# Per-tile hand-off from the norms to the matmuls, earlier start of the FFN gate projection, and a two-part store of the final outputs

A Trainium2 kernel in raw Bass, reviewed for correctness before it was run.

## The reference

~~~python
import math
import jax, jax.numpy as jnp
from jax import lax
import numpy as np
D_MODEL = 1024
BATCH = 1
SEQ = 512
DEPTH = 1
DEC_BATCH = 1
DEC_SEQ = 64
PAST_LEN = 512
CHUNK = 64
N_META = 16
QBLOCK = 128
EPS = 1e-6
D_SSM = 2 * D_MODEL
SSM_HEAD_DIM = 64
SSM_HEADS = D_SSM // SSM_HEAD_DIM
SSM_GROUPS = 8
SSM_HPG = SSM_HEADS // SSM_GROUPS
D_STATE = 128
CONV_W = 4
D_CONV = D_SSM + 2 * SSM_GROUPS * D_STATE
ATTN_HEADS = 16
ATTN_HEAD_DIM = 64
D_ATTN = ATTN_HEADS * ATTN_HEAD_DIM
D_FF = 2816
OFF_XBC = D_SSM
OFF_DT = OFF_XBC + D_CONV
OFF_Q = OFF_DT + SSM_HEADS
OFF_K = OFF_Q + D_ATTN
OFF_V = OFF_K + D_ATTN
OFF_F = OFF_V + D_ATTN
OFF_GS = OFF_F + ATTN_HEADS
OFF_GA = OFF_GS + D_MODEL
D_IN_PROJ = OFF_GA + D_MODEL
kernel_name = 'fox_ssd_gated_hybrid_stream'
def rmsnorm(x, g):
    xf = x.astype(jnp.float32)
    y = xf * lax.rsqrt(jnp.mean(xf * xf, axis=-1, keepdims=True) + EPS)
    return (y * g.astype(jnp.float32)).astype(x.dtype)
def swiglu(x, w_in, w_out):
    a, b = jnp.split(x @ w_in, 2, axis=-1)
    return (jax.nn.silu(a) * b) @ w_out
def pad_time(a, front, back):
    cfg = [(0, 0)] * a.ndim
    cfg[1] = (front, back)
    return jnp.pad(a, cfg)
def causal_conv(xbc, hist, w, b):
    L = xbc.shape[1]
    xp = jnp.concatenate([hist.astype(xbc.dtype), xbc], axis=1)
    out = b + w[0] * xp[:, 0:L]
    for j in range(1, CONV_W):
        out = out + w[j] * xp[:, j:j + L]
    return jax.nn.silu(out), xp[:, -(CONV_W - 1):]
def ssd_chunked(x, dt, a, bmat, cmat, init):
    b, L = x.shape[:2]
    nc = L // CHUNK
    xd = (x * dt[..., None]).reshape(b, nc, CHUNK, SSM_GROUPS, SSM_HPG, SSM_HEAD_DIM)
    adt = (a * dt).reshape(b, nc, CHUNK, SSM_GROUPS, SSM_HPG)
    a_cs = jnp.cumsum(jnp.moveaxis(adt, 2, -1), axis=-1)
    bc = bmat.reshape(b, nc, CHUNK, SSM_GROUPS, D_STATE)
    cc = cmat.reshape(b, nc, CHUNK, SSM_GROUPS, D_STATE)
    seg = a_cs[..., :, None] - a_cs[..., None, :]
    causal = jnp.tril(jnp.ones((CHUNK, CHUNK), bool))
    ldec = jnp.exp(jnp.where(causal, seg, -jnp.inf))
    cb = jnp.einsum('bclgn,bcsgn->bcgls', cc, bc)
    y_diag = jnp.einsum('bcgls,bcgrls,bcsgrp->bclgrp', cb, ldec, xd)
    decay_st = jnp.exp(a_cs[..., -1:] - a_cs)
    st = jnp.einsum('bcsgn,bcgrs,bcsgrp->bcgrpn', bc, decay_st, xd)
    chunk_dec = jnp.exp(a_cs[..., -1])
    def step(carry, inp):
        s_c, d_c = inp
        return carry * d_c[..., None, None] + s_c, carry
    init_g = init.astype(jnp.float32).reshape(b, SSM_GROUPS, SSM_HPG, SSM_HEAD_DIM, D_STATE)
    final, prev = lax.scan(step, init_g, (jnp.moveaxis(st, 1, 0), jnp.moveaxis(chunk_dec, 1, 0)))
    prev = jnp.moveaxis(prev, 0, 1)
    y_off = jnp.einsum('bclgn,bcgrpn,bcgrl->bclgrp', cc, prev, jnp.exp(a_cs))
    y = (y_diag + y_off).reshape(b, L, SSM_HEADS, SSM_HEAD_DIM)
    return y, final.reshape(b, SSM_HEADS, SSM_HEAD_DIM, D_STATE)
def ssm_branch(z, xbc, dt_raw, conv_hist, ssm_init, front, back, lw):
    b, L = z.shape[:2]
    f32 = jnp.float32
    xbc, conv_state = causal_conv(xbc, conv_hist, lw['conv_w'], lw['conv_b'])
    xs, bm, cm = jnp.split(xbc, [D_SSM, D_SSM + SSM_GROUPS * D_STATE], axis=-1)
    xs = xs.reshape(b, L, SSM_HEADS, SSM_HEAD_DIM).astype(f32)
    bm = bm.reshape(b, L, SSM_GROUPS, D_STATE).astype(f32)
    cm = cm.reshape(b, L, SSM_GROUPS, D_STATE).astype(f32)
    dt = jax.nn.softplus(dt_raw.astype(f32) + lw['dt_bias'].astype(f32))
    a = -jnp.exp(lw['a_log'].astype(f32))
    y, final = ssd_chunked(pad_time(xs, front, back), pad_time(dt, front, back), a,
                           pad_time(bm, front, back), pad_time(cm, front, back), ssm_init)
    y = y[:, front:front + L] + lw['d_skip'].astype(f32)[:, None] * xs
    y = y.reshape(b, L, D_SSM) * jax.nn.silu(z.astype(f32))
    yg = y.reshape(b, L, SSM_GROUPS, D_SSM // SSM_GROUPS)
    yg = yg * lax.rsqrt(jnp.mean(yg * yg, axis=-1, keepdims=True) + EPS)
    y = yg.reshape(b, L, D_SSM) * lw['ssm_norm'].astype(f32)
    return y.astype(z.dtype), conv_state, final.astype(z.dtype)
def fox_attend(q, k, v, cq, ck, q_pos, k_pos):
    b, Lq = q.shape[:2]
    nb = -(-Lq // QBLOCK)
    pad = nb * QBLOCK - Lq
    qb = jnp.moveaxis(pad_time(q, 0, pad).reshape(b, nb, QBLOCK, ATTN_HEADS, ATTN_HEAD_DIM), 1, 0)
    cqb = jnp.moveaxis(pad_time(cq, 0, pad).reshape(b, nb, QBLOCK, ATTN_HEADS), 1, 0)
    pb = jnp.pad(q_pos, (0, pad), mode='edge').reshape(nb, QBLOCK)
    ckh = jnp.moveaxis(ck, 1, 2)
    scale = ATTN_HEAD_DIM ** -0.5
    def block(args):
        qi, cqi, pi = args
        s = jnp.einsum('bqhd,bkhd->bhqk', qi, k, preferred_element_type=jnp.float32) * scale
        s = s + jnp.moveaxis(cqi, 1, 2)[..., None] - ckh[:, :, None, :]
        s = jnp.where(k_pos[None, :] <= pi[:, None], s, -jnp.inf)
        p = jax.nn.softmax(s, axis=-1)
        return jnp.einsum('bhqk,bkhd->bqhd', p.astype(v.dtype), v)
    out = lax.map(block, (qb, cqb, pb))
    return jnp.moveaxis(out, 0, 1).reshape(b, nb * QBLOCK, ATTN_HEADS, ATTN_HEAD_DIM)[:, :Lq]
def pre_mix(h, lw):
    h = h + 0.5 * swiglu(rmsnorm(h, lw['norm_ffn1']), lw['ffn1_w_in'], lw['ffn1_w_out'])
    return h, rmsnorm(h, lw['norm_mix'])
def split_kvf(p, f_bias):
    b, L = p.shape[:2]
    k, v, f = jnp.split(p, [D_ATTN, 2 * D_ATTN], axis=-1)
    logf = jax.nn.log_sigmoid(f.astype(jnp.float32) + f_bias.astype(jnp.float32))
    return (k.reshape(b, L, ATTN_HEADS, ATTN_HEAD_DIM), v.reshape(b, L, ATTN_HEADS, ATTN_HEAD_DIM), logf)
def empty_history(b, dtype):
    return (jnp.zeros((b, CONV_W - 1, D_CONV), dtype),
            jnp.zeros((b, SSM_HEADS, SSM_HEAD_DIM, D_STATE), jnp.float32),
            jnp.zeros((b, 0, ATTN_HEADS, ATTN_HEAD_DIM), dtype),
            jnp.zeros((b, 0, ATTN_HEADS, ATTN_HEAD_DIM), dtype),
            jnp.zeros((b, 0, ATTN_HEADS), jnp.float32))
def layer(h, lw, conv_hist, ssm_init, k_pre, v_pre, logf_pre, front, back):
    b, L = h.shape[:2]
    h, u = pre_mix(h, lw)
    proj = u @ lw['w_in']
    z, xbc, dt_raw, q, kvf, g_ssm, g_attn = jnp.split(proj, [OFF_XBC, OFF_DT, OFF_Q, OFF_K, OFF_GS, OFF_GA], axis=-1)
    k, v, logf = split_kvf(kvf, lw['f_bias'])
    q = q.reshape(b, L, ATTN_HEADS, ATTN_HEAD_DIM)
    o_ssm, conv_state, ssm_state = ssm_branch(z, xbc, dt_raw, conv_hist, ssm_init, front, back, lw)
    P = k_pre.shape[1]
    k_all = jnp.concatenate([k_pre.astype(k.dtype), k], axis=1)
    v_all = jnp.concatenate([v_pre.astype(v.dtype), v], axis=1)
    c_all = jnp.cumsum(jnp.concatenate([logf_pre.astype(jnp.float32), logf], axis=1), axis=1)
    o_attn = fox_attend(q, k_all, v_all, c_all[:, P:], c_all, P + jnp.arange(L), jnp.arange(P + L))
    merged = (jax.nn.sigmoid(g_ssm) * (o_ssm @ lw['w_br_ssm'])
              + jax.nn.sigmoid(g_attn) * (o_attn.reshape(b, L, D_ATTN) @ lw['w_br_attn']))
    h = h + merged @ lw['w_out']
    h = h + 0.5 * swiglu(rmsnorm(h, lw['norm_ffn2']), lw['ffn2_w_in'], lw['ffn2_w_out'])
    return h, k, v, logf, ssm_state, conv_state
def setup_inputs(seed: int = 0) -> dict:
    key = jax.random.key(seed)
    ks = jax.random.split(key, 27)
    f32 = jnp.float32
    def nrm(k, shape, scale=1.0):
        return jax.random.normal(k, shape, f32) * scale
    def gain(k, shape):
        return 1.0 + 0.02 * jax.random.normal(k, shape, f32)
    dt0 = jnp.exp(jax.random.uniform(ks[15], (DEPTH, SSM_HEADS), f32, math.log(1e-3), math.log(1e-1)))
    return {
        'x_prompt': nrm(ks[0], (BATCH, SEQ, D_MODEL)),
        'x_sample': nrm(ks[1], (DEC_BATCH, DEC_SEQ, D_MODEL)),
        'cache_k': nrm(ks[2], (DEPTH, DEC_BATCH, PAST_LEN, ATTN_HEADS, ATTN_HEAD_DIM)),
        'cache_v': nrm(ks[3], (DEPTH, DEC_BATCH, PAST_LEN, ATTN_HEADS, ATTN_HEAD_DIM)),
        'cache_logf': jax.nn.log_sigmoid(2.0 + nrm(ks[4], (DEPTH, DEC_BATCH, PAST_LEN, ATTN_HEADS))),
        'state_ssm': nrm(ks[5], (DEPTH, DEC_BATCH, SSM_HEADS, SSM_HEAD_DIM, D_STATE), 0.5),
        'state_conv': nrm(ks[6], (DEPTH, DEC_BATCH, CONV_W - 1, D_CONV)),
        'meta_tokens': nrm(ks[7], (N_META, D_MODEL)),
        'norm_ffn1': gain(ks[8], (DEPTH, D_MODEL)),
        'ffn1_w_in': nrm(ks[9], (DEPTH, D_MODEL, 2 * D_FF), D_MODEL ** -0.5),
        'ffn1_w_out': nrm(ks[10], (DEPTH, D_FF, D_MODEL), D_FF ** -0.5),
        'norm_mix': gain(ks[11], (DEPTH, D_MODEL)),
        'w_in': nrm(ks[12], (DEPTH, D_MODEL, D_IN_PROJ), D_MODEL ** -0.5),
        'conv_w': nrm(ks[13], (DEPTH, CONV_W, D_CONV), CONV_W ** -0.5),
        'conv_b': nrm(ks[14], (DEPTH, D_CONV), 0.02),
        'dt_bias': dt0 + jnp.log(-jnp.expm1(-dt0)),
        'a_log': jnp.log(jax.random.uniform(ks[16], (DEPTH, SSM_HEADS), f32, 1.0, 16.0)),
        'd_skip': gain(ks[17], (DEPTH, SSM_HEADS)),
        'f_bias': jax.random.uniform(ks[18], (DEPTH, ATTN_HEADS), f32, 0.5, 3.0),
        'ssm_norm': gain(ks[19], (DEPTH, D_SSM)),
        'w_br_ssm': nrm(ks[20], (DEPTH, D_SSM, D_MODEL), D_SSM ** -0.5),
        'w_br_attn': nrm(ks[21], (DEPTH, D_ATTN, D_MODEL), D_ATTN ** -0.5),
        'w_out': nrm(ks[22], (DEPTH, D_MODEL, D_MODEL), D_MODEL ** -0.5),
        'norm_ffn2': gain(ks[23], (DEPTH, D_MODEL)),
        'ffn2_w_in': nrm(ks[24], (DEPTH, D_MODEL, 2 * D_FF), D_MODEL ** -0.5),
        'ffn2_w_out': nrm(ks[25], (DEPTH, D_FF, D_MODEL), D_FF ** -0.5),
        'norm_final': gain(ks[26], (D_MODEL,)),
    }
def reference(x_prompt, x_sample, cache_k, cache_v, cache_logf, state_ssm, state_conv, meta_tokens,
              norm_ffn1, ffn1_w_in, ffn1_w_out, norm_mix, w_in, conv_w, conv_b, dt_bias, a_log, d_skip,
              f_bias, ssm_norm, w_br_ssm, w_br_attn, w_out, norm_ffn2, ffn2_w_in, ffn2_w_out, norm_final):
    bp = x_prompt.shape[0]
    bs = x_sample.shape[0]
    hp = jnp.concatenate([jnp.broadcast_to(meta_tokens[None].astype(x_prompt.dtype), (bp, N_META, D_MODEL)), x_prompt], axis=1)
    hs = x_sample
    meta_h = meta_tokens[None]
    st_p = []
    st_s = []
    for l in range(DEPTH):
        lw = {'norm_ffn1': norm_ffn1[l], 'ffn1_w_in': ffn1_w_in[l], 'ffn1_w_out': ffn1_w_out[l],
              'norm_mix': norm_mix[l], 'w_in': w_in[l], 'conv_w': conv_w[l], 'conv_b': conv_b[l],
              'dt_bias': dt_bias[l], 'a_log': a_log[l], 'd_skip': d_skip[l], 'f_bias': f_bias[l],
              'ssm_norm': ssm_norm[l], 'w_br_ssm': w_br_ssm[l], 'w_br_attn': w_br_attn[l], 'w_out': w_out[l],
              'norm_ffn2': norm_ffn2[l], 'ffn2_w_in': ffn2_w_in[l], 'ffn2_w_out': ffn2_w_out[l]}
        hp, kp, vp, lfp, sp, cp = layer(hp, lw, *empty_history(bp, hp.dtype), (-hp.shape[1]) % CHUNK, 0)
        st_p.append((kp, vp, lfp, sp, cp))
        _, u_m = pre_mix(meta_h, lw)
        k_m, v_m, lf_m = split_kvf(u_m @ lw['w_in'][:, OFF_K:OFF_GS], lw['f_bias'])
        k_pre = jnp.concatenate([jnp.broadcast_to(k_m, (bs,) + k_m.shape[1:]).astype(cache_k.dtype), cache_k[l]], axis=1)
        v_pre = jnp.concatenate([jnp.broadcast_to(v_m, (bs,) + v_m.shape[1:]).astype(cache_v.dtype), cache_v[l]], axis=1)
        lf_pre = jnp.concatenate([jnp.broadcast_to(lf_m, (bs,) + lf_m.shape[1:]), cache_logf[l].astype(jnp.float32)], axis=1)
        hs, ks_, vs_, lfs, ss, cs = layer(hs, lw, state_conv[l], state_ssm[l], k_pre, v_pre, lf_pre, 0, (-hs.shape[1]) % CHUNK)
        st_s.append((ks_, vs_, lfs, ss, cs))
        if l + 1 < DEPTH:
            meta_h = layer(meta_h, lw, *empty_history(1, meta_h.dtype), (-N_META) % CHUNK, 0)[0]
    y_prompt = rmsnorm(hp[:, N_META:], norm_final)
    y_sample = rmsnorm(hs, norm_final)
    k_prompt = jnp.stack([s[0] for s in st_p])
    v_prompt = jnp.stack([s[1] for s in st_p])
    logf_prompt = jnp.stack([s[2] for s in st_p])
    ssm_prompt = jnp.stack([s[3] for s in st_p])
    conv_prompt = jnp.stack([s[4] for s in st_p])
    k_sample = jnp.stack([s[0] for s in st_s])
    v_sample = jnp.stack([s[1] for s in st_s])
    logf_sample = jnp.stack([s[2] for s in st_s])
    ssm_sample = jnp.stack([s[3] for s in st_s])
    conv_sample = jnp.stack([s[4] for s in st_s])
    return (y_prompt, y_sample, k_prompt, v_prompt, logf_prompt, ssm_prompt, conv_prompt,
            k_sample, v_sample, logf_sample, ssm_sample, conv_sample)
_drawn_inputs = setup_inputs
def setup_inputs(seed=0):
    import zlib
    import numpy as np
    out = dict(_drawn_inputs(seed))
    spreads = {}
    factors = {'cache_logf': 42.04,
     'norm_ffn1': 4.837,
     'd_skip': 200.0,
     'ssm_norm': 33.457,
     'norm_ffn2': 21.722,
     'norm_final': 21.925,
     'cache_k': 8.0,
     'cache_v': 6.876}
    for name, (base, spread) in spreads.items():
        noise = np.random.default_rng([zlib.crc32(name.encode()), seed]).standard_normal(out[name].shape)
        drawn = base * np.exp(spread * noise) if base else spread * noise
        out[name] = __import__('jax').numpy.asarray(drawn.astype(out[name].dtype))
    for name, factor in factors.items():
        out[name] = (out[name] * factor).astype(out[name].dtype)
    return out
~~~

## The kernel before

This version passed the check below.

Parts that the change does not touch are left out, as marked.

~~~python
from contextlib import ExitStack, contextmanager
import concourse.bass as bass
from concourse import mybir
F32 = mybir.dt.float32
F32R = mybir.dt.float32r
BF16 = mybir.dt.bfloat16
ALU = mybir.AluOpType
ACT = mybir.ActivationFunctionType
AX = mybir.AxisListType
P = 128
D = 1024
SAMPLE = 64
META = 16
SEQ = 512
PROMPT = META + SEQ
TOK = SAMPLE + PROMPT
PAST = 512
KT = D // P
FF = 2816
HEADS = 16
HD = 64
SSM_HEADS = 32
GROUPS = 8
NSTATE = 128
D_SSM = 2048
D_CONV = 4096
OFF_XBC = D_SSM
OFF_DT = OFF_XBC + D_CONV
OFF_Q = OFF_DT + SSM_HEADS
OFF_K = OFF_Q + D
OFF_V = OFF_K + D
OFF_F = OFF_V + D
OFF_GS = OFF_F + HEADS
OFF_GA = OFF_GS + D
EPS = 1e-6
NEG = -1e30
SCALE = float(HD) ** -0.5
TILES = 5
ROWS = [128, 128, 128, 128, TOK - 512]
HALF = TOK // 2
BANK = 512
PC_CONVW, PC_CONVB, PC_NORM, PC_SSMN, PC_STATE, PC_END = 0, 128, 160, 192, 208, 304
NORM_FFN1, NORM_MIX, NORM_FFN2, NORM_FINAL = range(4)
CS_ = 3
CP_ = CS_ + SAMPLE + 3
CW = CP_ + PROMPT
CO = CW - 3
CHUNKS = [(0, 64), (64, 128), (128, 256), (256, 384), (384, 512), (512, TOK)]
THIRDS = [(0, 8), (8, 8), (16, 6)]
# ... lines 50 to 78 left out
PRIMED = 2
MID = ["z", "x", "bc", "z", "x", "bc", "v", "q0", "q1", "k"]
MID_SLOT = [1, 0] * 5
OUTS = {"z": TILES, "v": TILES, "x": 2, "bc": 2, "q0": 1, "q1": 1, "k": 2}
MID_OUTS = sum(OUTS[k] for k in MID)
OUT_AT = [sum(OUTS[k] for k in MID[:n]) for n in range(len(MID))]
MID_PER = [10, 5, 5, MID_OUTS, MID_OUTS, 0]
JOBS = 4 * TILES
STAGES = JOBS + 2
# ... lines 88 to 94 left out
QUARTERS = {1: [(0, 0), (0, 2), (0, 3), (0, 5)], 2: [(0, 3), (0, 6), (1, 1), (1, 3)], TILES: [(0, 2), (1, 2), (2, 2), (3, 2)]}
# ... lines 96 to 147 left out
FIRST_STEPS = [("rows", 0, 0)] + first_pieces(0)
SSD_STEPS = ssd_window([3, 4, 5], 0) + ssd_window([6, 7, 8, 9], 1)
LOOP_STEPS = SSD_STEPS + heads_window()
LAST_STEPS = SSD_STEPS + [("enter",), ("cache",)] + [("half", h) for h in range(2 * STAGES)] + [("leave",)]
# ... lines 152 to 166 left out
def fox_ssd_hybrid_kernel(nc, x_prompt, x_sample, cache_k, cache_v, cache_logf, state_ssm, state_conv,
# ... lines 168 to 173 left out
    with ctx:
        def sb(name, shape, dt=F32, scope=ctx):
            return scope.enter_context(nc.sbuf_tensor(name, shape, dt))
        def sem(name):
            return ctx.enter_context(nc.semaphore(name))
        h_spill = nc.dram_tensor("h_spill", [P, KT * TOK], F32).ap()
        oa_spill = nc.dram_tensor("oa_spill", [KT, P, TOK], F32).ap()
        os_spill = nc.dram_tensor("os_spill", [2 * KT, P, TOK], F32).ap()
        acs_rows = nc.dram_tensor("acs_rows", [SSM_HEADS, TOK], F32).ap()
        bias0_rows = nc.dram_tensor("bias0_rows", [HEADS, 2, PAST + P], F32).ap()
        biasp_rows = nc.dram_tensor("biasp_rows", [HEADS, PROMPT], F32).ap()
# ... lines 185 to 199 left out
        ps = ctx.enter_context(nc.psum_tensor("ps", [P, 8 * BANK], F32))
# ... lines 201 to 327 left out
        X_MIX = KT + FF // P + KT
# ... lines 329 to 460 left out
        def _(pool):
# ... lines 462 to 468 left out
            for half in range(2):
# ... lines 470 to 506 left out
                pool.memset(scanm[32:48, 64:65], 0.0).then_inc(consts, 1)
            pool.wait_ge(x_ready, X_MIX)
            pool.dma_start(h_spill, F1["h"][:, :, :].rearrange("p k t -> p (k t)")).then_inc(h_out, 16)
            pool.wait_ge(h_out, 16)
# ... lines 511 to 535 left out
            def mid(now, steps):
                for step in flat(steps):
                    i, kind, g = now, step[0], step[1] if len(step) > 1 else 0
                    if kind == "lin" and MID[g] == "z":
# ... lines 540 to 545 left out
                        link(pool.tensor_scalar(zt[0:m, b, :], zt[0:m, b, :], 1.0, None, ALU.add))
                        pool.tensor_tensor(zs[0:m, g, t, :], zt[0:m, b, :], zr[0:m, b, :], ALU.mult).then_inc(z_used, 1)
                    elif kind == "lin" and MID[g] == "x" and step[2] == 0:
                        i, g = now + step[3], g // 3
# ... lines 550 to 557 left out
                    elif kind == "s1":
                        t = step[2]
                        m, b, hs, tau = ROWS[t], (t + g) % 2, i * 8 + 4 * g, PRIMED + 5 * g + t
                        xv = xbt[0:m, b, 0:256].rearrange("p (h c) -> p h c", h=4)
                        pool.wait_ge(xb_ready, i * 10 + (tau + 1))
                        pool.wait_ge(yd_ready, i * 10 + (tau - 1))
                        pool.wait_ge(y_used, i * 10 + (tau - 1))
# ... lines 565 to 574 left out
            with looped(pool, 3, [chain], [2 * TILES]) as i:
                mid(i, LOOP_STEPS)
            mid(3, LAST_STEPS)
            pool.wait_ge(heads_left, 5)
            n = X_MIX
            for src, t0 in ((oa_spill, 0), (os_spill, 0), (os_spill, KT)):
                with looped(pool, 4, [], []) as i:
                    for b in range(2):
                        pool.wait_ge(x_ready, i * 2 + (n + b - 1))
                        settle()
                        pool.dma_start(G2["full"][:, b, :], src[bass.ds(i * 2 + (t0 + b), 1)].rearrange("o p t -> p (o t)"))\
                            .then_inc(stage_in[b], 16)
                n += KT
            pool.wait_ge(x_ready, n + KT)
            pool.dma_start(G2["h"][:, :, :].rearrange("p k t -> p (k t)"), h_spill).then_inc(h_back, 16)
            pool.wait_ge(fin_ready, KT)
            pool.dma_start(y_sample[0], ytok[0:64, 0, :]).then_inc(y_out, 16)
            pool.dma_start(y_prompt[0, 0:48], ytok[80:128, 0, :]).then_inc(y_out, 16)
            pool.dma_start(y_prompt[0, 48:432].rearrange("(t p) c -> p t c", p=P), ytok[:, 1:4, :]).then_inc(y_out, 16)
            pool.dma_start(y_prompt[0, 432:512], ytok[0:80, 4, :]).then_inc(y_out, 16)
            pool.wait_ge(y_out, 64)
        @block.scalar
        def _(act):
            st = Stream()
            chain, full, sq, rinvs, summed = Count(), Count(), Count(), Count(), Count()
            xhi = Count()
            for s in (sq_done, dec_ready, cst_ready, xb_ready, yT_ready, sto_ready, oT_ready):
                act.sem_inc(s, PRIMED)
            def link(ins):
                ins.then_inc(ach, 1)
                act.wait_ge(ach, chain.up())
            def split(slot, free_at, cols=256):
                act.wait_ge(raw_ready[slot], split_uses(slot))
                act.wait_ge(lin_out, free_at)
                act.activation(wh[:, slot, :, 0:cols], raw[:, slot, :, 0:cols], ACT.Copy).then_inc(hi_ready, 1)
            def split_quarter(slot, c, free_at, cols):
                if c == 0:
                    act.wait_ge(raw_ready[slot], split_uses(slot))
                    act.wait_ge(lin_out, free_at)
                k = slice(2 * c, 2 * c + 2)
                act.activation(wh[:, slot, k, 0:cols], raw[:, slot, k, 0:cols], ACT.Copy).then_inc(hi_ready if c == 3 else hi_part, 1)
            def split_uses(slot):
                st.uses[slot].up()
                u = st.uses[slot]
                return u.n * 32 if u.i is None or u.per == 0 else u.i * (32 * u.per) + u.n * 32
            def norm(dst):
# ... lines 621 to 626 left out
                act.wait_ge(rinv_ready, rinvs.up())
                act.activation(G["rs"][:, :], G["rs"][:, :], ACT.Sqrt).then_inc(rs_ready, 1)
                if dst is None:
                    return
                with looped(act, KT // 2, [full], [2]) as i:
                    for b in range(2):
                        act.wait_ge(full_ready, full(1))
                        act.activation(dst[:, bass.ds(i * 2 + b, 1), :], G["full"][:, b:b + 1, :], ACT.Copy).then_inc(xhi_ready, 1)
                        full.up()
            def ffn(slots, last=False):
                for t0, nt in THIRDS:
                    with looped(act, nt // 2, st.all() + [full], [2, 1, 1, 4, 0, 0, 2]) as i:
                        for n, s in enumerate(slots):
                            split(1 - s, st.out())
                            st.duo.up()
                            act.wait_ge(lin_out, st.out.up(2))
                            act.wait_ge(full_ready, full())
                            act.activation(in_halves(G["act"][:, :]), halves(4 * n), ACT.Silu).then_inc(gated, 1)
                            act.wait_ge(full_ready, full(1))
                            act.activation(G["xbh"][:, bass.ds(i * 2 + n, 1), :], G["full"][:, n:n + 1, :], ACT.Copy)\
                                .then_inc(xhi_ready, 1)
# ... lines 648 to 658 left out
            G = F1
# ... lines 660 to 663 left out
            act.wait_ge(par_T, 1)
            act.activation(par[:, :], bank(7, PC_END), ACT.Copy).then_inc(par_ready, 1)
            act.wait_ge(par_ready, 1)
            act.mul(parh[:, :], par[:, 0:PC_NORM], 0.5).then_inc(par_ready, 1)
            for f in range(KT):
                act.wait_ge(lin_out, f + 1)
# ... lines 670 to 672 left out
            ffn((0, 1))
            act.wait_ge(dve_free, PRIMED + 3 * KT)
            act.wait_ge(x_ready, KT + FF // P)
            norm(xah)
            split(1, st.out())
# ... lines 678 to 716 left out
            def mid(now, steps):
                for step in flat(steps):
# ... lines 719 to 776 left out
                    elif kind == "cst":
# ... lines 778 to 780 left out
                        else:
                            act.wait_ge(yT_out, i * 32 + 16)
                        act.activation(cst[:, :, :], bank(6, 1024, 3).rearrange("p (k c) -> p k c", k=2), ACT.Copy).then_inc(cst_ready, 1)
                    elif kind == "s1":
                        t = step[2]
                        m, b, tau = ROWS[t], (t + g) % 2, 5 * g + t
                        act.wait_ge(xb_T, i * 10 + (tau + 1))
                        act.wait_ge(st_ready, i * 10 + (PRIMED + tau - 1))
                        act.activation(xbt[0:m, b, :], bank(4, 384, m), ACT.Copy).then_inc(xb_ready, 1)
                        act.wait_ge(seg_ready, i * 10 + (PRIMED + tau + 1))
                        act.activation(eb[0:m, :, 0:m], eb[0:m, :, 0:m], ACT.Exp).then_inc(e_ready, 1)
                    elif kind == "s2":
                        t = step[2]
                        m, tau = ROWS[t], 5 * g + t
                        act.wait_ge(yg_ready, i * 10 + (PRIMED + tau + 1))
                        act.wait_ge(sq_done, i * 10 + (PRIMED + tau))
                        act.activation(junk[0:m, :], yg[0:m, t, :], ACT.Square, accum_out=ssq[0:m, t:t + 1]).then_inc(sq_done, 1)
                    elif kind == "s3":
                        act.wait_ge(rv_ready, i * 2 + (g + 1))
                        act.activation(ssq[:, 0:4], ssq[:, 0:4], ACT.Sqrt)
                        act.activation(ssq[0:80, 4:5], ssq[0:80, 4:5], ACT.Sqrt).then_inc(rt_ready, 1)
                        for j, b in enumerate((6, 4)):
# ... lines 803 to 805 left out
                            act.activation(yT[:, j, :], bank(b, TOK), ACT.Copy,
                                           scale=par[:, bass.ds(i * 4 + (PC_SSMN + 2 * g + j), 1)]).then_inc(yT_ready, 1)
                    elif kind == "s4":
                        act.wait_ge(sf_T, i * 2 + (PRIMED + g + 1))
                        if g:
                            act.wait_ge(sto_out, i * 64 + 32)
                        act.activation(sto[:, :, :].rearrange("p a b -> p (a b)"), bank(6, 512), ACT.Copy).then_inc(sto_ready, 1)
                    elif kind == "enter":
                        act.wait_ge(ssd_left, i + 1)
# ... lines 815 to 823 left out
                    elif kind == "leave":
                        for p in range(2):
                            act.wait_ge(o_T, i * 2 + (p + 1))
                            act.activation(oT[:, p, :], bank(4 + 2 * p, TOK), ACT.Copy).then_inc(oT_ready, 1)
            mid(0, FIRST_STEPS)
            with looped(act, 3, st.all() + [chain], MID_PER + [0]) as i:
                mid(i, LOOP_STEPS)
            mid(3, LAST_STEPS)
            G = G2
            stage = [Count(), Count()]
            def x_upper(dst, k, b):
                u = stage[b]
                u.up()
                act.wait_ge(stage_in[b], u.n * 16 if u.i is None else u.i * (16 * u.per) + u.n * 16)
                act.activation(dst[:, bass.ds(k, 1), :], G["full"][:, b:b + 1, :], ACT.Copy).then_inc(xhi_ready, 1)
            act.wait_ge(heads_left, 5)
# ... lines 840 to 851 left out
            for part, dst in enumerate((xah, G["xbh"], xah, None)):
# ... lines 853 to 855 left out
                with looped(act, 2, st.all() + stage, [2, 1, 1, 4, 0, 4] + [2 * loads, 2 * loads]) as i:
                    for n, s in enumerate((1, 0)):
                        split(1 - s, st.out())
                        st.duo.up()
                        for u in range(2):
# ... lines 861 to 865 left out
                            elif dst is not None:
                                act.wait_ge(dve_free, PRIMED + 3 * KT + st.dve())
                                act.activation(dst[:, bass.ds(m, 1), :], G["h"][:, bass.ds(m, 1), :], ACT.Copy).then_inc(xhi_ready, 1)
            act.wait_ge(dve_free, PRIMED + 7 * KT)
            act.wait_ge(x_ready, X_MIX + 4 * KT)
            norm(xah)
            ffn((1, 0), last=True)
            act.wait_ge(dve_free, PRIMED + 7 * KT + 3 * KT)
            norm(None)
            for f in range(KT):
                act.wait_ge(fin_T, PRIMED + f + 1)
                pv = bank(2 * (f % 4), TILES * P).rearrange("p (t c) -> p t c", t=TILES)
                act.activation(ytok[:, 0:4, f * P:(f + 1) * P], pv[:, 0:4, :], ACT.Copy)
                act.activation(ytok[0:80, 4, f * P:(f + 1) * P], pv[0:80, 4, :], ACT.Copy).then_inc(fin_ready, 1)
        @block.vector
        def _(dve):
# ... lines 882 to 885 left out
            def link(ins):
                ins.then_inc(dch, 1)
                dve.wait_ge(dch, chain.up())
            def split(slot, cols=256):
                dve.wait_ge(hi_ready, nsplit.up())
                dve.tensor_tensor(wl[:, slot, :, 0:cols], raw[:, slot, :, 0:cols], wh[:, slot, :, 0:cols].bitcast(F32), ALU.subtract)\
                    .then_inc(split_done, 1)
            def split_quarter(slot, c, cols):
                if c < 3:
                    dve.wait_ge(hi_part, hparts.up())
                else:
                    dve.wait_ge(hi_ready, nsplit.up())
                k = slice(2 * c, 2 * c + 2)
                ins = dve.tensor_tensor(wl[:, slot, k, 0:cols], raw[:, slot, k, 0:cols], wh[:, slot, k, 0:cols].bitcast(F32), ALU.subtract)
                if c == 3:
                    ins.then_inc(split_done, 1)
            def x_lower(dst, k, src, hi):
                dve.wait_ge(xhi_ready, xhi.up())
                dve.tensor_tensor(dst[:, bass.ds(k, 1), :], src, hi[:, bass.ds(k, 1), :].bitcast(F32), ALU.subtract)\
                    .then_inc(x_ready, 1)
            def norm(which, split_it=True):
                dve.wait_ge(sq_summed, summed.up(KT))
                link(dve.tensor_scalar(in_halves(G["rs"][:, :]), halves(0), 1.0 / D, EPS, ALU.mult, ALU.add))
                dve.reciprocal(G["rs"][:, :], G["rs"][:, :]).then_inc(rinv_ready, 1)
                dve.wait_ge(rs_ready, roots.up())
                with looped(dve, KT // 2, [full, xhi], [2, 2 * split_it]) as i:
                    for b in range(2):
                        k = i * 2 + b
                        if not split_it:
                            dve.wait_ge(fin_T, i * 2 + (PRIMED + b - 1))
                        dve.scalar_tensor_tensor(out=G["full"][:, b, :], in0=G["h"][:, bass.ds(k, 1), :].rearrange("p o t -> p (o t)"),
                                                 scalar=par[:, bass.ds(i * 2 + (PC_NORM + KT * which + b), 1)],
                                                 in1=G["rs"][:, :], op0=ALU.mult, op1=ALU.mult).then_inc(full_ready, 1)
                        full.up()
                        if split_it:
                            dve.wait_ge(full_ready, full())
                            x_lower(xal, k, G["full"][:, b:b + 1, :], xah)
            def add_to_h(m, b, again):
                dve.wait_ge(lin_out, st.out.up())
                if again:
                    dve.wait_ge(dve_free, st.dve(PRIMED + 1 - KT))
                hm = in_halves(G["h"][:, bass.ds(m, 1), :].rearrange("p o t -> p (o t)"))
                dve.scalar_tensor_tensor(out=hm, in0=halves(b), scalar=0.5, in1=hm, op0=ALU.mult, op1=ALU.add)\
                    .then_inc(dve_free, 1)
                st.dve.up()
            def ffn(slots, last=False):
                for t0, nt in THIRDS:
                    with looped(dve, nt // 2, st.all() + [full, xhi, nsplit, hid], [2, 1, 1, 4, 0, 0, 2, 2, 2, 2]) as i:
                        for n, s in enumerate(slots):
                            split(1 - s)
                            st.duo.up()
                            st.uses[s].up()
                            st.out.up(2)
                            dve.wait_ge(gated, hid.up())
                            dve.tensor_tensor(in_halves(G["full"][:, n, :]), in_halves(G["act"][:, :]), halves(4 * n + 2), ALU.mult)\
                                .then_inc(full_ready, 1)
                            full.up()
                            dve.wait_ge(full_ready, full())
                            x_lower(G["xbl"], i * 2 + n, G["full"][:, n:n + 1, :], G["xbh"])
                    if last and t0 + nt == FF // P:
                        for n, s in enumerate(slots * 2):
                            if n < 3:
                                split(1 - s)
                            for u in range(2):
                                add_to_h(2 * n + u, 2 * ((2 * n + u) % 4), True)
                        return
                    with looped(dve, 2, st.all() + [nsplit], [2, 1, 1, 4, 0, 4, 2]) as i:
                        for n, s in enumerate(slots):
                            split(1 - s)
# ... lines 955 to 960 left out
            G = F1
            split(0)
            norm(NORM_FFN1)
            ffn((0, 1))
            dve.wait_ge(dve_free, PRIMED + 3 * KT)
            norm(NORM_MIX)
            split(1)
# ... lines 968 to 984 left out
            dve.memset(tstack[96:128, SAMPLE:P], 0.0)
            dve.tensor_tensor(tstack[64:96, :], tdec[:, :], tx[0:32, :], ALU.mult).then_inc(t_dve, 1)
            link(dve.tensor_copy(tcm[:, :], tsum[32:48, 0:SAMPLE + META]))
            dve.wait_ge(t_pe, 1)
# ... lines 989 to 993 left out
            dve.tensor_scalar(nb0[:, 1, PAST + SAMPLE:], tsum[32:48, SAMPLE:P], -1.0, None, ALU.mult)
            dve.tensor_scalar(nbp[:, :], tsum[32:48, SAMPLE:], -1.0, None, ALU.mult).then_inc(t_dve, 1)
            def heads4(ap, m):
                return ap.unsqueeze(2).to_broadcast([m, 4, HD])
            def by_head(ap):
                return ap.rearrange("p (h c) -> p h c", h=4)
            def stage(i, n):
                k = n - 2
                if k >= 0:
# ... lines 1003 to 1006 left out
                    dve.tensor_scalar(otok[0:m, t, HD * hh:HD * hh + HD], bank(7, HD, m, at=256),
                                      rinv[0:m, k % 4:k % 4 + 1], None, ALU.mult).then_inc(o_ready, 1)
                if n < JOBS:
                    hh, t = n // 5, n % 5
# ... lines 1011 to 1016 left out
                    dve.scalar_tensor_tensor(out=scores(t), in0=bank(4, w, m, at=BANK - before), scalar=SCALE, in1=bs,
                                             op0=ALU.mult, op1=ALU.add).then_inc(s_free, 1)
                    dve.wait_ge(s_free, i * JOBS + (PRIMED + n + 1))
                    dve.tensor_reduce(mx[0:m, n % 4:n % 4 + 1], scores(t), AX.X, ALU.max, negate=True).then_inc(mx_ready, 1)
            def mid(now, steps):
                for step in flat(steps):
# ... lines 1023 to 1047 left out
                    elif kind == "s1":
# ... lines 1049 to 1059 left out
                        dve.wait_ge(cb_ready, i * 10 + (tau + 1))
                        dve.tensor_tensor(cbm[0:m, 0:m], bank(5, m, m), mask01[0:m, min(t, 1), 0:m], ALU.mult).then_inc(cbm_ready, 1)
                        dve.wait_ge(cbm_ready, i * 10 + (PRIMED + tau + 1))
                        dve.wait_ge(e_ready, i * 10 + (tau + 1))
                        dve.wait_ge(yd_ready, i * 10 + (PRIMED + tau - 1))
                        dve.tensor_tensor(mb[0:m, tau % 2, :, 0:m], eb[0:m, :, 0:m],
                                          cbm[0:m, 0:m].unsqueeze(1).to_broadcast([m, 4, m]), ALU.mult).then_inc(m_ready, 1)
                    elif kind == "s2":
                        t = step[2]
                        m, tau = ROWS[t], 5 * g + t
                        dve.wait_ge(st_ready, i * 10 + (PRIMED + tau + 1))
                        if t == 0:
                            dve.wait_ge(dec_ready, i * 2 + (PRIMED + g + 1))
                            dve.wait_ge(sini_ready, i * 2 + (g + 1))
                            dve.wait_ge(sf_T, i * 2 + (g + PRIMED))
# ... lines 1075 to 1098 left out
                        dve.scalar_tensor_tensor(out=yg[0:m, t, :], in0=y1[0:m, :], scalar=0.5, in1=zs[0:m, g, t, :],
                                                 op0=ALU.mult, op1=ALU.mult).then_inc(yg_ready, 1)
                    elif kind == "s3":
                        dve.wait_ge(sq_done, i * 10 + (PRIMED + 5 * g + 5))
                        parts = (ssq[:, 0:4], ssq[0:80, 4:5])
                        for a in parts:
# ... lines 1105 to 1121 left out
            G = G2
# ... lines 1123 to 1129 left out
            for part, (hi, lo) in enumerate(((xah, xal), (G["xbh"], G["xbl"]), (xah, xal), (None, None))):
                if part == 3:
                    dve.wait_ge(h_back, 16)
                with looped(dve, 2, [nsplit, xhi, st.out, st.dve, chain], [2, 4 * (part < 3), 4, 4, 4 * (part in (1, 2))]) as i:
                    for n, s in enumerate((1, 0)):
                        split(1 - s)
                        for u in range(2):
# ... lines 1137 to 1144 left out
                            if part:
                                dve.wait_ge(dve_free, st.dve(PRIMED))
                            ins = dve.scalar_tensor_tensor(out=to, in0=gt, scalar=1.0, in1=halves(b), op0=ALU.add, op1=ALU.mult)
                            if part:
                                link(ins)
                                ins = dve.tensor_tensor(hm, hm, to, ALU.add)
                            ins.then_inc(dve_free, 1)
                            st.dve.up()
                            if part == 2:
                                dve.wait_ge(dve_free, st.dve(PRIMED))
                            src = G["h"][:, bass.ds(m, 1), :] if part == 2 else G["full"][:, u:u + 1, :]
                            x_lower(lo, m, src, hi)
            dve.wait_ge(dve_free, PRIMED + 7 * KT)
            norm(NORM_FFN2)
            ffn((1, 0), last=True)
            dve.wait_ge(dve_free, PRIMED + 7 * KT + 3 * KT)
            norm(NORM_FINAL, split_it=False)
        @block.tensor
        def _(pe):
            st = Stream()
            nsq, xr, full = Count(), Count(), Count()
            for s in (sq_summed, cst_T, sraw_T, st_ready, yo_ready, yd_ready, yT_T, sf_T, fin_T):
                pe.sem_inc(s, PRIMED)
            def duo_split():
                pe.wait_ge(split_done, st.duo(PRIMED + 1))
                st.duo.up()
            def unit(slot, j, xh, xl, nk, b, before_last=None, between=lambda k: None):
                for k in range(nk):
                    if before_last is not None and k == nk - 1:
                        before_last()
                    for w, x in ((wh, xh), (wh, xl), (wl, xh)):
                        for a in range(2):
                            ins = pe.matmul(bank(b + a, HALF), w[:, slot, k, j * P:(j + 1) * P], x[:, k, a * HALF:(a + 1) * HALF],
                                            start=(k == 0 and w is wh and x is xh), stop=(k == nk - 1 and w is wl))
                    if k == nk - 1:
                        ins.then_inc(lin_out, 1)
                    between(k)
                st.out.up()
            def token_tile(slot, t, b, between):
                m = ROWS[t]
                for k in range(KT):
                    for w, x in ((wh, xah), (wh, xal), (wl, xah)):
                        ins = pe.matmul(bank(b, 256, m), x[:, k, t * P:t * P + m], w[:, slot, k, :],
                                        start=(k == 0 and w is wh and x is xah), stop=(k == KT - 1 and w is wl))
# ... lines 1189 to 1192 left out
            def norm():
                def square(b, first=False, last=False):
                    pe.wait_ge(sq_ready, nsq.up())
                    for a in range(2):
                        ins = pe.matmul(bank(a, HALF), ones[:, :], G["full"][:, b, a * HALF:(a + 1) * HALF],
                                        start=first, stop=last)
                    ins.then_inc(sq_summed, 1)
                square(0, first=True)
                square(1)
                with looped(pe, KT // 2 - 2, [nsq], [2]) as i:
                    for b in range(2):
                        square(b)
                square(0)
                square(1, last=True)
            def ffn(slots, last=False):
                for t0, nt in THIRDS:
                    with looped(pe, nt // 2, st.all() + [full], [2, 0, 0, 4, 0, 0, 2]) as i:
                        for n, s in enumerate(slots):
                            duo_split()
                            pe.wait_ge(full_ready, full(-1))
                            pe.wait_ge(dve_free, st.dve(PRIMED - 2 * (n == 0)))
                            unit(s, 0, xah, xal, KT, 4 * n)
                            unit(s, 1, xah, xal, KT, 4 * n + 2)
                            full.up()
                    xr.up(nt)
                    with looped(pe, 2, st.all(), [2, 0, 0, 4, 0, 4]) as i:
                        for n, s in enumerate(slots):
                            duo_split()
                            for u in range(2):
                                pe.wait_ge(x_ready, xr() - 1)
                                pe.wait_ge(dve_free, st.dve(PRIMED - 1))
                                unit(s, u, G["xbh"], G["xbl"], nt, 2 * (2 * n + u),
                                     before_last=lambda: pe.wait_ge(x_ready, xr()))
                                st.dve.up()
            def turn(out, in_):
                k = in_.shape[0]
                return pe.transpose(out, in_, ident[0:k, 0:k])
            G = F1
            pe.wait_ge(consts, 2)
            pe.wait_ge(par_in, 16 * 9)
            turn(bank(7, P), prow[:, 0, :])
            turn(bank(7, 80, at=P), prow[0:80, 1, :])
            turn(bank(7, 96, at=208), prow[0:96, 2, :]).then_inc(par_T, 1)
            for f in range(KT):
                if f % 4 == 0:
                    pe.wait_ge(x_in[f // 4], 16 * 5)
                if f >= 3:
                    pe.wait_ge(act_free, f - 2)
                for t in range(TILES):
                    ins = turn(bank(2 * (f % 3), ROWS[t], at=t * P), xin[0:ROWS[t], t, (f % 4) * P:(f % 4 + 1) * P])
                ins.then_inc(lin_out, 1)
            norm()
            full.up(KT)
            xr.up(KT)
            pe.wait_ge(x_ready, xr())
            ffn((0, 1))
            norm()
            full.up(KT)
            xr.up(KT)
            pe.wait_ge(x_ready, xr())
            duo_split()
            unit(0, 0, xah, xal, KT, 0)
            pe.wait_ge(t_in, 16 * 4)
            for a in range(4):
                ins = turn(bank(5, P, 16, at=a * P), clf[:, a, :])
            ins.then_inc(t_pe, 1)
            pe.wait_ge(t_dve, 3)
            pe.wait_ge(t_act, 3)
            for t in range(TILES):
                m = ROWS[t]
                turn(bank(6, P, m, at=t * P), tstack[:, t * P:t * P + m])
                ins = turn(bank(4, 48, m, at=64 * t), tsteps[:, t * P:t * P + m])
            ins.then_inc(t_pe, 1)
            st.act.up()
            def give(i, k):
                hh, t = k // 5, k % 5
                m, nb = ROWS[t], key_blocks(t)
# ... lines 1270 to 1319 left out
            def mid(i, steps):
                for step in steps:
# ... lines 1322 to 1324 left out
                    elif kind == "lin":
                        n, t = step[1], step[2]
                        def between(k, within=step[4]):
                            mid(i, [inner for at, inner in within if at == k])
                        k, b = MID[n], lin_bank(n, t)
# ... lines 1330 to 1341 left out
                    elif kind == "prep":
                        pe.wait_ge(oT_ready, i * 2 + PRIMED)
                        pe.wait_ge(sto_ready, i * 2 + (PRIMED + g))
                        pe.wait_ge(sraw_in, i * 32 + 16 * (g + 1))
                        turn(bank(6, P), sraw[:, 0, :])
# ... lines 1347 to 1354 left out
                    elif kind == "s1":
                        t = step[2]
                        m, tau, c = ROWS[t], 5 * g + t, slice(t * P, t * P + ROWS[t])
                        if t == 0:
                            pe.wait_ge(cv_done, i * 8 + (PRIMED + 4 * g + 4))
                            pe.wait_ge(cst_ready, i * 2 + (PRIMED + g + 1))
                        pe.wait_ge(xb_ready, i * 10 + (PRIMED + tau))
                        for j in range(3):
                            ins = turn(bank(4, P, m, at=j * P), cv[:, j, c])
# ... lines 1364 to 1366 left out
                    elif kind == "s2":
# ... lines 1368 to 1375 left out
                        pe.wait_ge(xd_ready, i * 10 + (tau + 1))
                        pe.wait_ge(xb_ready, i * 10 + (PRIMED + tau + 1))
                        pe.wait_ge(s_ready, i * 10 + (PRIMED + tau))
                        if t == 0:
# ... lines 1380 to 1400 left out
                    elif kind == "s4":
                        pe.wait_ge(yT_ready, i * 4 + (PRIMED + 2 * g + 1))
                        for k, s in enumerate((sfin[:, :], spr[:, 0, :])):
                            for j in range(2):
                                ins = turn(bank(6, P, at=256 * k + j * P), s[:, j * P:(j + 1) * P])
                        ins.then_inc(sf_T, 1)
                    elif kind == "enter":
                        pe.wait_ge(act_free, i * MID_OUTS + (KT + 1 + MID_OUTS))
                        pe.wait_ge(sto_ready, i * 2 + (PRIMED + 2))
                        pe.wait_ge(yT_ready, i * 4 + (PRIMED + 4))
                        for n in range(3):
                            for t in range(2 * n, min(2 * n + 2, TILES)):
# ... lines 1413 to 1432 left out
            G = G2
            pe.wait_ge(oT_ready, PRIMED + 8)
            pe.wait_ge(s_free, PRIMED + 4 * JOBS)
            for part in range(2):
# ... lines 1437 to 1442 left out
                            st.act.up()
            pe.wait_ge(act_free, st.act())
            for xh, xl in ((G["xbh"], G["xbl"]), (xah, xal), (G["xbh"], G["xbl"]), (xah, xal)):
                xr.up(KT)
                pe.wait_ge(x_ready, xr())
                with looped(pe, 2, st.all(), [2, 0, 0, 4, 0, 4]) as i:
                    for n, s in enumerate((1, 0)):
                        duo_split()
                        for u in range(2):
                            pe.wait_ge(dve_free, st.dve(PRIMED - 1))
                            unit(s, u, xh, xl, KT, 2 * (2 * n + u))
                            st.dve.up()
            norm()
            full.up(KT)
            xr.up(KT)
            pe.wait_ge(x_ready, xr())
            ffn((1, 0))
            norm()
            for f in range(KT):
                pe.wait_ge(full_ready, full.up())
                if f >= 4:
                    pe.wait_ge(fin_ready, f - 3)
                for t in range(TILES):
                    ins = turn(bank(2 * (f % 4), P, ROWS[t], at=t * P), G["full"][:, f % 2, t * P:t * P + ROWS[t]])
                ins.then_inc(fin_T, 1)
_INS = ["x_prompt", "x_sample", "cache_k", "cache_v", "cache_logf", "state_ssm", "state_conv", "meta_tokens",
        "norm_ffn1", "ffn1_w_in", "ffn1_w_out", "norm_mix", "w_in", "conv_w", "conv_b", "dt_bias", "a_log", "d_skip",
        "f_bias", "ssm_norm", "w_br_ssm", "w_br_attn", "w_out", "norm_ffn2", "ffn2_w_in", "ffn2_w_out", "norm_final"]
_OUTS = [(1, SEQ, D), (1, SAMPLE, D), (1, 1, PROMPT, HEADS, HD), (1, 1, PROMPT, HEADS, HD), (1, 1, PROMPT, HEADS),
         (1, 1, SSM_HEADS, HD, NSTATE), (1, 1, 3, D_CONV), (1, 1, SAMPLE, HEADS, HD), (1, 1, SAMPLE, HEADS, HD),
         (1, 1, SAMPLE, HEADS), (1, 1, SSM_HEADS, HD, NSTATE), (1, 1, 3, D_CONV)]
def kernel(**inputs):
# ... lines 1475 to 1480 left out
    for name in _INS:
        a = _np.ascontiguousarray(inputs[name])
        arrays[f"in_{name}_dram"] = a
        args.append(nc.dram_tensor(f"in_{name}_dram", a.shape, _mybir.dt.from_np(a.dtype), kind="ExternalInput").ap())
    for i, shape in enumerate(_OUTS):
        args.append(nc.dram_tensor(f"out_{i}_dram", shape, _mybir.dt.float32, kind="ExternalOutput").ap())
# ... lines 1487 to 1490 left out
~~~

## The change

The change shortens the waits around the RMS norms and the FFN. The VectorE norm is software-pipelined: it scales tile k+1 while ScalarE rounds tile k, and TensorE starts each projection as soon as the first normalised tile is ready instead of waiting for all eight. In the FFN the gate matmul waits only for the Silu that last read its banks, through a primed `gated` semaphore, and the up matmul still waits for the product. The final outputs go out in two column halves, so the first store overlaps the last transposes.

~~~diff
--- before.py
+++ after.py
@@ -586,20 +586,22 @@
                             .then_inc(stage_in[b], 16)
                 n += KT
             pool.wait_ge(x_ready, n + KT)
             pool.dma_start(G2["h"][:, :, :].rearrange("p k t -> p (k t)"), h_spill).then_inc(h_back, 16)
-            pool.wait_ge(fin_ready, KT)
-            pool.dma_start(y_sample[0], ytok[0:64, 0, :]).then_inc(y_out, 16)
-            pool.dma_start(y_prompt[0, 0:48], ytok[80:128, 0, :]).then_inc(y_out, 16)
-            pool.dma_start(y_prompt[0, 48:432].rearrange("(t p) c -> p t c", p=P), ytok[:, 1:4, :]).then_inc(y_out, 16)
-            pool.dma_start(y_prompt[0, 432:512], ytok[0:80, 4, :]).then_inc(y_out, 16)
-            pool.wait_ge(y_out, 64)
+            for f in (KT // 2, KT):
+                c = slice((f - KT // 2) * P, f * P)
+                pool.wait_ge(fin_ready, f)
+                pool.dma_start(y_prompt[0, 48:432, c].rearrange("(t p) c -> p t c", p=P), ytok[:, 1:4, c]).then_inc(y_out, 16)
+                pool.dma_start(y_sample[0, :, c], ytok[0:64, 0, c]).then_inc(y_out, 16)
+                pool.dma_start(y_prompt[0, 0:48, c], ytok[80:128, 0, c]).then_inc(y_out, 16)
+                pool.dma_start(y_prompt[0, 432:512, c], ytok[0:80, 4, c]).then_inc(y_out, 16)
+            pool.wait_ge(y_out, 128)
         @block.scalar
         def _(act):
             st = Stream()
             chain, full, sq, rinvs, summed = Count(), Count(), Count(), Count(), Count()
             xhi = Count()
-            for s in (sq_done, dec_ready, cst_ready, xb_ready, yT_ready, sto_ready, oT_ready):
+            for s in (gated, sq_done, dec_ready, cst_ready, xb_ready, yT_ready, sto_ready, oT_ready):
                 act.sem_inc(s, PRIMED)
             def link(ins):
                 ins.then_inc(ach, 1)
                 act.wait_ge(ach, chain.up())
@@ -907,20 +909,27 @@
                 dve.wait_ge(sq_summed, summed.up(KT))
                 link(dve.tensor_scalar(in_halves(G["rs"][:, :]), halves(0), 1.0 / D, EPS, ALU.mult, ALU.add))
                 dve.reciprocal(G["rs"][:, :], G["rs"][:, :]).then_inc(rinv_ready, 1)
                 dve.wait_ge(rs_ready, roots.up())
-                with looped(dve, KT // 2, [full, xhi], [2, 2 * split_it]) as i:
+                def scaled(i, k):
+                    dve.scalar_tensor_tensor(out=G["full"][:, k % 2, :], in0=G["h"][:, bass.ds(i * 2 + k, 1), :].rearrange("p o t -> p (o t)"),
+                                             scalar=par[:, bass.ds(i * 2 + (PC_NORM + KT * which + k), 1)],
+                                             in1=G["rs"][:, :], op0=ALU.mult, op1=ALU.mult).then_inc(full_ready, 1)
+                    full.up()
+                if not split_it:
+                    with looped(dve, KT // 2, [full], [2]) as i:
+                        for b in range(2):
+                            dve.wait_ge(fin_T, i * 2 + (PRIMED + b - 1))
+                            scaled(i, b)
+                    return
+                scaled(0, 0)
+                with looped(dve, KT // 2 - 1, [full, xhi], [2, 2]) as i:
                     for b in range(2):
-                        k = i * 2 + b
-                        if not split_it:
-                            dve.wait_ge(fin_T, i * 2 + (PRIMED + b - 1))
-                        dve.scalar_tensor_tensor(out=G["full"][:, b, :], in0=G["h"][:, bass.ds(k, 1), :].rearrange("p o t -> p (o t)"),
-                                                 scalar=par[:, bass.ds(i * 2 + (PC_NORM + KT * which + b), 1)],
-                                                 in1=G["rs"][:, :], op0=ALU.mult, op1=ALU.mult).then_inc(full_ready, 1)
-                        full.up()
-                        if split_it:
-                            dve.wait_ge(full_ready, full())
-                            x_lower(xal, k, G["full"][:, b:b + 1, :], xah)
+                        scaled(i, b + 1)
+                        x_lower(xal, i * 2 + b, G["full"][:, b:b + 1, :], xah)
+                scaled(0, KT - 1)
+                x_lower(xal, KT - 2, G["full"][:, 0:1, :], xah)
+                x_lower(xal, KT - 1, G["full"][:, 1:2, :], xah)
             def add_to_h(m, b, again):
                 dve.wait_ge(lin_out, st.out.up())
                 if again:
                     dve.wait_ge(dve_free, st.dve(PRIMED + 1 - KT))
@@ -935,9 +944,9 @@
                             split(1 - s)
                             st.duo.up()
                             st.uses[s].up()
                             st.out.up(2)
-                            dve.wait_ge(gated, hid.up())
+                            dve.wait_ge(gated, PRIMED + hid.up())
                             dve.tensor_tensor(in_halves(G["full"][:, n, :]), in_halves(G["act"][:, :]), halves(4 * n + 2), ALU.mult)\
                                 .then_inc(full_ready, 1)
                             full.up()
                             dve.wait_ge(full_ready, full())
@@ -1161,16 +1170,18 @@
             norm(NORM_FINAL, split_it=False)
         @block.tensor
         def _(pe):
             st = Stream()
-            nsq, xr, full = Count(), Count(), Count()
+            nsq, xr, full, hid = Count(), Count(), Count(), Count()
             for s in (sq_summed, cst_T, sraw_T, st_ready, yo_ready, yd_ready, yT_T, sf_T, fin_T):
                 pe.sem_inc(s, PRIMED)
             def duo_split():
                 pe.wait_ge(split_done, st.duo(PRIMED + 1))
                 st.duo.up()
-            def unit(slot, j, xh, xl, nk, b, before_last=None, between=lambda k: None):
+            def unit(slot, j, xh, xl, nk, b, before_last=None, between=lambda k: None, tiles_after=None):
                 for k in range(nk):
+                    if tiles_after is not None:
+                        pe.wait_ge(x_ready, tiles_after + k + 1)
                     if before_last is not None and k == nk - 1:
                         before_last()
                     for w, x in ((wh, xh), (wh, xl), (wl, xh)):
                         for a in range(2):
@@ -1205,14 +1216,16 @@
                 square(0)
                 square(1, last=True)
             def ffn(slots, last=False):
                 for t0, nt in THIRDS:
-                    with looped(pe, nt // 2, st.all() + [full], [2, 0, 0, 4, 0, 0, 2]) as i:
+                    with looped(pe, nt // 2, st.all() + [full, hid], [2, 0, 0, 4, 0, 0, 2, 2]) as i:
                         for n, s in enumerate(slots):
                             duo_split()
+                            pe.wait_ge(dve_free, st.dve(PRIMED - 2 * (n == 0)))
+                            pe.wait_ge(gated, hid(PRIMED - 1))
+                            hid.up()
+                            unit(s, 0, xah, xal, KT, 4 * n, tiles_after=xr() - KT if t0 == n == 0 else None)
                             pe.wait_ge(full_ready, full(-1))
-                            pe.wait_ge(dve_free, st.dve(PRIMED - 2 * (n == 0)))
-                            unit(s, 0, xah, xal, KT, 4 * n)
                             unit(s, 1, xah, xal, KT, 4 * n + 2)
                             full.up()
                     xr.up(nt)
                     with looped(pe, 2, st.all(), [2, 0, 0, 4, 0, 4]) as i:
@@ -1243,16 +1256,14 @@
                 ins.then_inc(lin_out, 1)
             norm()
             full.up(KT)
             xr.up(KT)
-            pe.wait_ge(x_ready, xr())
             ffn((0, 1))
             norm()
             full.up(KT)
             xr.up(KT)
-            pe.wait_ge(x_ready, xr())
             duo_split()
-            unit(0, 0, xah, xal, KT, 0)
+            unit(0, 0, xah, xal, KT, 0, tiles_after=xr() - KT)
             pe.wait_ge(t_in, 16 * 4)
             for a in range(4):
                 ins = turn(bank(5, P, 16, at=a * P), clf[:, a, :])
             ins.then_inc(t_pe, 1)
@@ -1454,9 +1465,8 @@
                             st.dve.up()
             norm()
             full.up(KT)
             xr.up(KT)
-            pe.wait_ge(x_ready, xr())
             ffn((1, 0))
             norm()
             for f in range(KT):
                 pe.wait_ge(full_ready, full.up())
~~~

## The check

The check is the build for the chip, then a run in the instruction-level simulator with its race detector on. The run must end, and the outputs must be finite and agree with the reference within bounds. The ways it can end:

A. it passes
B. a data race: two accesses to the same memory (SBUF, PSUM or DRAM) that nothing orders, a PSUM bank conflict among them
C. a semaphore race: a wait that different increments can meet, or an increment or clear that is not ordered with a wait and can change what the wait sees
D. deadlock or hang: instructions wait on each other for ever, whether the build finds the cycle, the simulator stops, or the run times out
E. NaN or inf turns up in an output or on the way
F. wrong values: finite, but they differ from the reference by more than the check allows
G. a read of memory that was never written or still holds another tile's data, or an access out of bounds
H. the build refuses the kernel: no space, an operand or instruction that the hardware rules do not allow, or a check of the builder such as low-precision accumulation
I. the chip stops the program with an error

## The review, before the run

**`gated`.** ScalarE now primes it with 2, and VectorE's wait moves by the same amount (`PRIMED + hid.up()`). At use u, TensorE waits for `hid(PRIMED - 1)` = u+1, which means u-1 Silus are done, so use u-2 is included. That Silu was the last reader of banks 4n and 4n+1, which `unit(s, 0, ...)` overwrites. Banks 4n+2 and 4n+3 are read by VectorE's product, and `full(-1)` still guards them before unit 1. `hid` is in the `looped` list at 2 per trip with two `up()` calls, and it carries on over thirds and both FFNs, as VectorE's does. The first two waits (1 and 2) are met by the priming, so there is no cycle.

**Start of a third.** `dve_free` at `PRIMED - 2*(n == 0)` is kept and still precedes both units. The last two residual adds read banks 4 to 7, while n=0 writes 0 to 3.

**`tiles_after`.** `xr() - KT` is the `x_ready` count before the norm, so tile k waits for base+k+1. VectorE's `x_lower` increments in order 0..7, each after ScalarE's `xhi_ready`, so both `xah[k]` and `xal[k]` are written. n=0, j=0 waits through k=7, so later units need no further wait. `xr` is not a looped counter, so later trips repeat waits already met.

The sums in banks 0 and 1 are read by the linked `tensor_scalar` before any `x_lower`. The first tile wait therefore also protects those banks from the first matmul. The PSUM page of the Trainium skill makes same-bank, same-quadrant overlap between engines an error; none appears here.

**Norm indices.**
- Scaling covers 0, then 1..6 over three trips, then 7.
- Lowering covers 0..5, then 6 and 7.
- Loop counts are 2 `full` and 2 `xhi` per trip, with totals of 8 and 8.
- Buffer parity matches: `k % 2` for the write, `b` for the read.

**Dropped `full_ready` wait.** `x_lower` waits on `xhi_ready`, which ScalarE raises only after its own wait on `full_ready`. Read-after-write on `full` therefore stays ordered through ScalarE. ScalarE's read of a slot is also finished before VectorE overwrites it.

**Least trusted place.** `x_lower(xal, i * 2 + b, ...)` reads `full[b]`, and the next VectorE instruction, `scaled`, writes that same slot with no wait on `x_ready`. For example, lowering tile 0 from slot 0 is followed at once by scaling tile 2 into slot 0. The old order put a `full_ready` self-wait for the other slot in between.

This is write-after-read on one in-order engine. The VectorE page of the Trainium skill reports stale reads for same-engine read-after-write, which this is not: the earlier instruction streams its inputs before the later one can write. A detector that demands completion of every earlier same-engine access would flag it. The self-wait on `sq_done` before rewriting `junk` shows care over same-engine overwrites, so that risk is real.

**Final stores.** The column slices are 0:512 and 512:1024. `fin_ready` at 4 and 8 follows the ScalarE copies in order. The rows 64, 48, 384 and 80 are unchanged. Eight DMAs give 128, which matches the last wait. The first half's reads and the later copies touch disjoint columns of `ytok`, though their rows interleave.

**Final norm.** The `split_it=False` branch keeps its `fin_T` waits, index and two increments per trip. Static `bass.ds` offsets were already used by `add_to_h`.

**Order and deadlock.** `duo_split` now precedes the x waits, but VectorE needs nothing later from TensorE to finish its norm or split. `x_ready` still reaches `X_MIX` for the spill. Arithmetic and uninitialised-read exposure are unchanged.

A 0.65, B 0.24, C 0.02, D 0.03, E 0.01, F 0.02, G 0.01, H 0.01, I 0.01.

Forecast: A

## The result

The version failed with a data race.

~~~text
RaceCondition: Single-core race (core 0)
WRITE(full1) without proper synchronization with prior op READ(full1) which is DVE instruction #6, but this WRITE is only synchronized with DVE instructions through #4.
Prior Instruction I-4437 : DVE TensorTensor out=[dt.float32r@xal_set:R[DVE_tmp_4444][[4736, 128], [1, 592]]] in=[dt.float32@full1_set:[[1184, 128], [1, 592]], dt.float32@xah_set:R[DVE_tmp_4442][[4736, 128], [1, 592]]] op=AluOpType.subtract  update:S[x_ready]++1
Current Instruction I-4446 : DVE TensorScalarPtr out=[dt.float32@full1_set:[[1184, 128], [1, 592]]] in=[dt.float32@h1_set:R[DVE_tmp_4453][[4736, 128], [1, 592]], dt.float32@par_set:R[DVE_tmp_4459][[304, 128], [1, 1]], dt.float32@rs1_set:[[592, 128], [1, 592]]] op0=AluOpType.mult reverse0=False op1=AluOpType.mult reverse1=False apply_transpose=False is_tensor_scalar_addr=False is_scalar_tensor_tensor=True is_tensor_tensor_scan=False negate_second_output=False  update:S[full_ready]++1
~~~

## The repair

A later version passed the same check. Against the failing version:

~~~diff
--- before.py
+++ after.py
@@ -916,23 +916,24 @@
                                              in1=G["rs"][:, :], op0=ALU.mult, op1=ALU.mult).then_inc(full_ready, 1)
                     full.up()
                 if not split_it:
                     with looped(dve, KT // 2, [full], [2]) as i:
                         for b in range(2):
                             dve.wait_ge(fin_T, i * 2 + (PRIMED + b - 1))
                             scaled(i, b)
                     return
                 scaled(0, 0)
+                scaled(0, 1)
                 with looped(dve, KT // 2 - 1, [full, xhi], [2, 2]) as i:
                     for b in range(2):
-                        scaled(i, b + 1)
                         x_lower(xal, i * 2 + b, G["full"][:, b:b + 1, :], xah)
-                scaled(0, KT - 1)
+                        dve.wait_ge(x_ready, xhi())
+                        scaled(i, b + 2)
                 x_lower(xal, KT - 2, G["full"][:, 0:1, :], xah)
                 x_lower(xal, KT - 1, G["full"][:, 1:2, :], xah)
             def add_to_h(m, b, again):
                 dve.wait_ge(lin_out, st.out.up())
                 if again:
                     dve.wait_ge(dve_free, st.dve(PRIMED + 1 - KT))
                 hm = in_halves(G["h"][:, bass.ds(m, 1), :].rearrange("p o t -> p (o t)"))
                 dve.scalar_tensor_tensor(out=hm, in0=halves(b), scalar=0.5, in1=hm, op0=ALU.mult, op1=ALU.add)\
                     .then_inc(dve_free, 1)
~~~

## Why

The change rebuilt the split branch of the VectorE `norm` as a software pipeline and lost the wait that protected the two-slot buffer `full`. Three lines cause the fault:

- `scaled(0, 0)` before the loop
- `scaled(i, b + 1)`, which writes `G["full"][:, k % 2, :]`
- `x_lower(xal, i * 2 + b, G["full"][:, b:b + 1, :], xah)`, which reads slot `b`

In the first trip, `b = 0` scales tile 1 into slot 1 and lowers tile 0 out of slot 0. Then `b = 1` scales tile 2 into slot 0. Between that read and that write, VectorE waits for nothing.

The tool's numbers fit the first norm, counted from the printed lines:

1. `split(0)` is #1.
2. The linked `tensor_scalar` is #2.
3. `reciprocal` is #3.
4. `scaled` of tile 0 is #4.
5. `scaled` of tile 1 is #5.
6. `x_lower` of tile 0 is #6.
7. `scaled` of tile 2 is #7, the write reported.

The last wait VectorE passed is `dve.wait_ge(xhi_ready, xhi.up())` in front of #6. ScalarE raises that semaphore after its own wait on `full_ready`, which tile 0's scaling (#4) raised. So VectorE knows completion "only synchronized with DVE instructions through #4", while the read is #6. The register offsets on `xal`, `h1` and `par` show that both instructions sit in the loop.

The old order was safe. Scaling tile 1 was followed by `dve.wait_ge(full_ready, full())`. That increment comes from an instruction issued after tile 0's lowering, so it also covered the read before tile 2 was written. The edit dropped this wait; `xhi_ready` does cover the data for `x_lower`. The wait had a second job, and nothing replaced it.

As far as the printed lines show (the body of `looped` is left out), the same gap stands before every write of tiles 2 to 6 in the loop, and before `scaled(0, KT - 1)`, which overwrites the slot tile 5 was lowered from. The tool stopped at the first. The other calls, `NORM_MIX` and `NORM_FFN2`, share the code, but no run shows them failing.

The repair's essential line is `dve.wait_ge(x_ready, xhi())`. `x_lower` raises `x_ready` once and advances `xhi` once. The wait after it therefore requires that very lowering to have finished before its slot is rewritten. This is a real completion wait and cures the race.

The other edits in the repair reshape the pipeline to suit it. `scaled(0, 1)` is hoisted. The loop lowers tile k and then scales tile k+2, as `scaled(i, b + 2)`. `scaled(0, KT - 1)` disappears because the loop now reaches tile 7. Totals stay at 8 scalings and 8 lowerings.

Keeping the failing order and waiting on `x_ready` before each `scaled` after the first should also do (not run).

The primed `gated`, `tiles_after`, the moved waits in the FFN and the two-part stores have nothing to do with the fault. They are unchanged in the version that passed.

One point rests on inference: four lines at the head of the VectorE block are left out. The count fits exactly if they issue no datapath instruction.

## On a chip

Nothing shown settles harm on a chip. The Trainium skill's page "VectorE: DVE Perf Modes" says the next operation does not start until the pipe empties, which makes this write-after-read look harmless, but it adds that an instruction that is not held starts earlier, and its measurements of stale data between two instructions concern read-after-write only. The check proves only that the kernel does not state the order.

## The review in hindsight

The review found the exact pair: "lowering tile 0 from slot 0 is followed at once by scaling tile 2 into slot 0". It named this the least trusted place, gave B 0.24, and still chose A.

The step that went wrong was to rest the forecast on "This is write-after-read on one in-order engine", backed by "the earlier instruction streams its inputs before the later one can write". The hazard is named correctly, but choosing A on it assumed the race detector accepts issue order on one engine as ordering, although the review itself wrote that a detector demanding completion would flag the pair. No line shown supports the assumption.

Its earlier paragraph on the dropped `full_ready` wait asked only whether the data `x_lower` reads, and ScalarE's read, were still ordered. It did not ask what else the wait had ordered, although it noted later that the wait used to stand between the two accesses.

Counting would have made the gap concrete. Before writing tile 2, the latest wait VectorE had passed was the one on `xhi_ready`, which reaches back to the scaling of tile 0, two instructions before the read. The FFN loop beside it still has a `full_ready` self-wait between a lowering and the next product into the same slot.

## What to carry to other kernels

Before deleting a semaphore wait, list every earlier access it covers, not only the data the next line reads. In this check, a wait on the increment that a later VectorE instruction raises on completion also covered the reads of the VectorE instructions issued before it; an increment on a `nop`, a `sem_inc` or a DMA is not such a completion signal unless its engine has first waited for those instructions or drained. When a double-buffered loop is rotated, take each slot rewrite and find the wait that covers the last read of that slot, even when reader and writer are on one engine. This check's race detector did not accept program order on VectorE as ordering for a write after a read.
